# A change to a kernel

A Trainium2 kernel in Tile. Each change is traced through the code before it is run; then its result is given, and at the end why.

## The inputs

From the reference program:

~~~python
D_MODEL = 2048
BATCH = 1
SEQ = 256
DEPTH = 1
N_MEM = 256
MLSTM_WIDTH = D_MODEL // 2
MLSTM_HEADS = 4
MLSTM_HEAD_DIM = MLSTM_WIDTH // MLSTM_HEADS
MLSTM_CHUNK = 64
CONV_WIDTH = 4
ATTN_WIDTH = D_MODEL - MLSTM_WIDTH
ATTN_HEAD_DIM = 128
ATTN_HEADS = ATTN_WIDTH // ATTN_HEAD_DIM
DILATED_PATTERNS = ((128, 1), (512, 4), (2048, 16))
ATTN_BLOCK = 128
REL_BUCKETS = 32
REL_MAX_DISTANCE = 2048
XATTN_HEADS = 4
XATTN_HEAD_DIM = D_MODEL // XATTN_HEADS
FFN_HIDDEN = -(-8 * D_MODEL // (3 * 256)) * 256
DEEPNORM_ALPHA = (2 * DEPTH) ** 0.25
DEEPNORM_BETA = (8 * DEPTH) ** -0.25
LN_EPS = 1e-5
IN_SPLITS = (MLSTM_WIDTH, MLSTM_WIDTH, MLSTM_WIDTH, MLSTM_WIDTH, MLSTM_HEADS, MLSTM_HEADS,
             ATTN_WIDTH, ATTN_WIDTH, ATTN_WIDTH)
IN_WIDTH = sum(IN_SPLITS)
kernel_name = "hymba_mlstm_dilated_attn_deepnorm"
_drawn_inputs = setup_inputs
def setup_inputs(seed: int = 0) -> dict:
    key = jax.random.key(seed)
    ks = jax.random.split(key, 24)
    nrm = lambda k, shape, scale: jax.random.normal(k, shape, jnp.float32) * scale
    beta = DEEPNORM_BETA
    col_scales = (1.0, 1.0, beta, 1.0, 1.0, 1.0, 1.0, 1.0, beta)
    col_scale = jnp.concatenate([jnp.full((n,), s, jnp.float32) for n, s in zip(IN_SPLITS, col_scales)])
    x = nrm(ks[0], (BATCH, SEQ, D_MODEL), 1.0)
    mem = nrm(ks[1], (BATCH, N_MEM, D_MODEL), 1.0)
    w_in = nrm(ks[2], (DEPTH, D_MODEL, IN_WIDTH), D_MODEL ** -0.5) * col_scale
    forget_init = jnp.tile(jnp.linspace(3.0, 6.0, MLSTM_HEADS, dtype=jnp.float32)[None], (DEPTH, 1))
    gate_b = jnp.concatenate([nrm(ks[3], (DEPTH, MLSTM_HEADS), 0.1),
                              forget_init + nrm(ks[4], (DEPTH, MLSTM_HEADS), 0.1)], axis=-1)
    conv_w = nrm(ks[5], (DEPTH, CONV_WIDTH, 2 * MLSTM_WIDTH), CONV_WIDTH ** -0.5)
    conv_b = nrm(ks[6], (DEPTH, 2 * MLSTM_WIDTH), 0.02)
    mh_g = 1.0 + nrm(ks[7], (DEPTH, MLSTM_WIDTH), 0.02)
    rel_bias = nrm(ks[8], (REL_BUCKETS, ATTN_HEADS), 0.5)
    w_out = nrm(ks[9], (DEPTH, D_MODEL, D_MODEL), D_MODEL ** -0.5) * beta
    xq = nrm(ks[10], (DEPTH, D_MODEL, D_MODEL), D_MODEL ** -0.5)
    xk = nrm(ks[11], (DEPTH, D_MODEL, D_MODEL), D_MODEL ** -0.5)
    xv = nrm(ks[12], (DEPTH, D_MODEL, D_MODEL), D_MODEL ** -0.5) * beta
    xo = nrm(ks[13], (DEPTH, D_MODEL, D_MODEL), D_MODEL ** -0.5) * beta
    w1 = nrm(ks[14], (DEPTH, D_MODEL, FFN_HIDDEN), D_MODEL ** -0.5)
    w3 = nrm(ks[15], (DEPTH, D_MODEL, FFN_HIDDEN), D_MODEL ** -0.5)
    w2 = nrm(ks[16], (DEPTH, FFN_HIDDEN, D_MODEL), FFN_HIDDEN ** -0.5) * beta
    ln_g = 1.0 + nrm(ks[17], (DEPTH, 3, D_MODEL), 0.02)
    ln_b = nrm(ks[18], (DEPTH, 3, D_MODEL), 0.02)
    return {"x": x, "mem": mem, "w_in": w_in, "gate_b": gate_b, "conv_w": conv_w, "conv_b": conv_b,
            "mh_g": mh_g, "rel_bias": rel_bias, "w_out": w_out, "xq": xq, "xk": xk, "xv": xv,
            "xo": xo, "w1": w1, "w3": w3, "w2": w2, "ln_g": ln_g, "ln_b": ln_b}
def setup_inputs(seed=0):
    import zlib
    import numpy as np
    out = dict(_drawn_inputs(seed))
    spreads = {}
    factors = {'conv_b': 8.0, 'mh_g': 8.0, 'rel_bias': 3.089}
    for name, (base, spread) in spreads.items():
        noise = np.random.default_rng([zlib.crc32(name.encode()), seed]).standard_normal(out[name].shape)
        drawn = base * np.exp(spread * noise) if base else spread * noise
        out[name] = __import__('jax').numpy.asarray(drawn.astype(out[name].dtype))
    for name, factor in factors.items():
        out[name] = (out[name] * factor).astype(out[name].dtype)
    return out
~~~

## The kernel

This version passes the check below. Parts that the changes do not touch are left out, as marked.

~~~python
import math
from contextlib import ExitStack
import numpy as np
import concourse.bass as bass
import concourse.tile as tile
from concourse import mybir
from concourse._compat import with_exitstack
from concourse.masks import make_identity
F32 = mybir.dt.float32
F32R = mybir.dt.float32r
ACT = mybir.ActivationFunctionType
ALU = mybir.AluOpType
AX = mybir.AxisListType
PSUM = bass.MemoryType.PSUM
DRAM = bass.MemoryType.DRAM
P = 128
D = 2048
S = 256
KT = D // P
FFN = 5632
HT = FFN // P
MH, MD = 4, 256
AH, AD = 8, 128
XH, XD = 4, 512
BUCKETS = 32
MAX_DIST = 2048
ALPHA = 2.0 ** 0.25
EPS = 1e-5
NEG = -1.0e30
U = 2 * S - 1
W = 1024
NSLOT, RAW, SPLIT = 34, 3, 5
LAG, HEAD, POOLED, LAG2 = 6, 8, 5, 8
WARM = 2
SEVENS = (2, 4, 6, 8, 10, 13, 15, 17)
VALUES = (1, 4, 6)
MIXED = (2, 4, 6)
PLANS = {g: [0, 1, (2,), 3, (4,), 5, (6,), 7] for g in range(2, FFN // 256, 2)} | {2: [0, 1, (2,), 3, (4,), 5, 6, 7]}
PLAN_A = [0, 1, 3, (2,), (4,), 5, (6,), 7, (8,), (10,), 9, 11]
# ... lines 40 to 45 stand in the diff
QM, KM, VM, OM, GI, QA, KA, VA = 0, 1024, 2048, 3072, 4096, 4104, 5128, 6152
QK_GROUPS = [QA, KA, QA + 512, KA + 512, QM, KM, QM + 512, KM + 512]
V_GROUPS = [VA, VM, OM]
@with_exitstack
def decoder_layer(ctx: ExitStack, tc: tile.TileContext, A):
    nc = tc.nc
    V, SC, G, T = nc.vector, nc.scalar, nc.gpsimd, nc.tensor
    CONV = V
    const = ctx.enter_context(tc.tile_pool(name="const", bufs=1))
    up = ctx.enter_context(tc.tile_pool(name="up", bufs=1))
    wp = ctx.enter_context(tc.tile_pool(name="wp", bufs=SPLIT))
    small = ctx.enter_context(tc.tile_pool(name="small", bufs=4))
    pg = ctx.enter_context(tc.tile_pool(name="pg", bufs=5, space=PSUM))
    ps = ctx.enter_context(tc.tile_pool(name="ps", bufs=3, space=PSUM))
    dram = ctx.enter_context(tc.tile_pool(name="dram", bufs=1, space=DRAM))
    free_slots = list(range(NSLOT))
    free_halves = []
    held = {}
    def big(name, dt=F32R):
        i = free_slots.pop(0)
        t = up.tile([P, 1024], dt, tag=f"u{i}", name=name)
        held[id(t)] = (i, t)
        return t
    def slot(name):
        if len(free_halves) < 3 and free_slots:
            t = big(name, F32)
            i, _ = held.pop(id(t))
            pair = {"i": i, "free": 2}
            for c in range(2):
                free_halves.append((t[:, c * 512 : (c + 1) * 512], pair))
        t, pair = free_halves.pop(0)
# ... lines 77 to 79 left out
    def free(*tiles):
        for t in tiles:
            where, _ = held.pop(id(t))
            if isinstance(where, int):
                free_slots.append(where)
                continue
            where["free"] += 1
            if where["free"] == 2:
                free_halves[:] = [x for x in free_halves if x[1] is not where]
                free_slots.append(where["i"])
            else:
                free_halves.append((t, where))
    def bank(name):
        return pg.tile([P, 512], F32, tag="g", name=name)
    def sbank(name):
        return ps.tile([P, 512], F32, tag="s", name=name)
    def as_f32(t):
        return t.bitcast(F32)
    latest = {}
    def split(hi, lo, src):
        SC.copy(hi, src)
        latest["lo"] = V.tensor_tensor(out=lo, in0=src, in1=as_f32(hi), op=ALU.subtract).ins
    def upper_part(hi, lo, src):
        SC.copy(hi, src)
        return lambda: V.tensor_tensor(out=lo, in0=src, in1=as_f32(hi), op=ALU.subtract)
    def split_rows(src, name):
        t = big(name)
        split(t[:, :512], t[:, 512:], src)
        return t
    class Operand:
        def __init__(self, name):
            self.name, self.parts, self.mixed = name, {}, {}
        def views(self, j):
            if j not in self.parts:
                self.parts[j] = big(f"{self.name}{j}")
            v = self.parts[j].rearrange("p (s x t) -> p s x t", s=2, x=2)
            return v[:, :, 0], v[:, :, 1]
        def put(self, j, src):
            split(*self.views(j), src.rearrange("p (s t) -> p s t", s=2))
        def mix(self, j, src):
            d = slot(f"{self.name}d{j}")
            a11, a21, a12, a22 = (src[:, i * P : (i + 1) * P] for i in range(4))
            s1, s3, s2, s4 = (d[:, i * P : (i + 1) * P] for i in range(4))
            V.tensor_tensor(out=s1, in0=a21, in1=a22, op=ALU.subtract)
# ... lines 124 to 128 left out
        def mix_again(self, j):
            r = slot(f"{self.name}r{j}")
            hi, lo = (as_f32(v) for v in self.views(j))
            V.tensor_tensor(out=r.rearrange("p (s t) -> p s t", s=2), in0=hi, in1=lo, op=ALU.add)
            self.mix(j, r)
            free(r)
# ... lines 135 to 141 left out
        def free(self, j):
            free(self.parts.pop(j))
            if j in self.mixed:
                free(self.mixed.pop(j))
        def get(self, kt, x, a=0, n=S):
            at = (kt % 2) * 512 + x * S + a
            return self.parts[kt // 2][:, at : at + n]
# ... lines 149 to 158 left out
    def fetch(src, name):
        def get(b):
            w = wp.tile([P, 2, W], F32, tag="w", name=f"{name}w{b}", bufs=RAW)
            nc.sync.dma_start(out=w, in_=src[b])
            return w
        return get
    def fetch_pair(src, name):
        def get(b):
            w = wp.tile([P, 2, W], F32, tag="w", name=f"{name}w{b}", bufs=RAW)
            for c in range(2):
                nc.sync.dma_start(
                    out=w[:, :, c * 512 : (c + 1) * 512],
                    in_=src[c][b // 2][:, b % 2].rearrange("p (s c) -> p s c", s=2),
                )
            return w
        return get
    def plain(get, b, name, kept=()):
# ... lines 176 to 186 left out
    def weights(src, n, name, load=None):
# ... lines 188 to 223 left out
        banks = token_banks(name)
# ... lines 225 to 238 left out
        V.tensor_tensor(out=t2[:, :512], in0=t[:, :512], in1=q[:, 3], op=ALU.add)
        V.tensor_tensor(out=t2[:, 512:], in0=t2[:, :512], in1=q[:, 2], op=ALU.add)
        for to, x, n in (("P1", w[:, 0], 1), (("P2", "P3"), w[:, 1], 2), (("P5", "P7"), t, 2), (("Q6", "Q4"), t2, 2)):
# ... lines 242 to 248 left out
    def gemm_seven(op, get, nkt, name, plan, early, order=None, kept=range(0), last=False, leave=False, between=None):
        order = order or list(range(nkt))
        of = {i: bank(f"{name}{i}") for i in ("P2", "P3", "Q4", "E", "P1")}
        of |= {i: sbank(f"{name}{i}") for i in ("P5", "P7", "Q6")}
        banks = [[of["P2"], of["P3"]], [of["Q4"], of["E"]]]
# ... lines 254 to 259 left out
        def tile_products(m, n, wh, wl, cols=range(2)):
# ... lines 261 to 268 left out
        behind = []
# ... lines 270 to 292 left out
        def rest():
            for c in range(2):
                for n, wh, wl in behind:
                    yield tile_products(1, n, wh, wl, (c,))
            for n, wh, wl in behind:
                free(wh, wl)
                if last and n % 2:
                    op.free(order[n] // 2)
        if leave:
            return banks, rest()
        for _ in rest():
            pass
        return banks
    class Stream:
        def __init__(self, ahead):
            self.ahead, self.tiles, self.work = ahead, [], {}
        def tile(self, prepare, first, second=None):
            self.tiles.append((prepare, first, second))
            return len(self.tiles) - 1
        def at(self, t, place, f, *args):
            self.work.setdefault((t, place), []).append((f, args))
        def run(self):
            waiting = iter(self.tiles)
            def upper():
                tile = next(waiting, None)
                return tile[0]() if tile else lambda: None
            def do(t, place):
                for f, args in self.work.pop((t, place), ()):
                    f(*args)
            for _ in range(self.ahead):
                upper()()
            for t, (_, first, second) in enumerate(self.tiles):
# ... lines 325 to 334 left out
            for t, place in sorted(self.work):
                do(t, place)
    class Group:
        turns = 0
        def __init__(self, stream, op, get, name, plan, order=None, last=False, kept=()):
            self.op, self.get, self.name, self.last, self.kept, self.behind = op, get, name, last, kept, []
            self.order = order or list(range(2 * len(plan)))
            self.begun, self.w, self.of = set(), {}, None
            self.final = [b for b in plan if isinstance(b, int)][-1]
            self.final7 = [b for b in plan if not isinstance(b, int)][-1][0]
            self.begin = len(stream.tiles)
            for step in plan:
                (self.plain if isinstance(step, int) else self.seven)(stream, step)
            self.end = len(stream.tiles) - 1
        def banks(self):
            return [[self.of[i] for i in pair] for pair in (("P2", "P3"), ("Q4", "E"))]
        def product(self, to, lhsT, rhs, end):
            if self.of is None:
                names = ("P2", "P3", "Q4", "E", "P1")
                n = Group.turns % 5
                Group.turns += 1
                self.of = {i: bank(f"{self.name}{i}") for i in names[n:] + names[:n]}
                self.of |= {i: sbank(f"{self.name}{i}") for i in ("P5", "P7", "Q6")}
            T.matmul(self.of[to], lhsT, rhs, start=to not in self.begun, stop=end)
            self.begun.add(to)
        def plain(self, stream, b):
            for i in range(2):
                n, parts = 2 * b + i, []
                def prepare(i=i, n=n, parts=parts):
                    if i == 0:
                        self.w[b] = self.get(b)
                    if n in self.kept:
                        parts += [big(f"{self.name}{x}{n}") for x in "hl"]
                    else:
                        parts += [wp.tile([P, W], F32R, tag=f"w{x}", name=f"{self.name}{x}{n}") for x in "hl"]
                    return upper_part(*parts, self.w[b][:, i])
                def products(m, cols=range(2), n=n, parts=parts):
                    wh, wl = parts
                    xh, xl = (self.op.get(self.order[n], x, m * P, P) for x in (0, 1))
                    to = (("P2", "P3"), ("Q4", "E"))[m]
                    for c in cols:
                        cs = slice(c * 512, (c + 1) * 512)
                        self.product(to[c], xh, wh[:, cs], False)
# ... lines 378 to 383 stand in the diff
                    stream.tile(prepare, lambda p=products: p(0))
                    self.behind.append(lambda c, p=products: p(1, (c,)))
                else:
                    stream.tile(prepare, lambda p=products: p(0), lambda p=products: p(1))
        def seven(self, stream, step):
            (b,) = step
            j, s = self.order[2 * b] // 2, {}
            def into(parts, x, n=2):
                parts += [wp.tile([P, W], F32R, tag=f"w{i}", name=f"{self.name}{i}{b}") for i in "hl"]
                return upper_part(*(p[:, : 512 * n] for p in parts), x[:, : 512 * n])
            def one(parts):
                s["w"], s["t"] = self.get(b), big(f"{self.name}t{b}", F32)
                s["q"] = s["w"].rearrange("p i (c n) -> p (i c) n", c=2)
# ... lines 397 to 401 left out
            def two(parts):
                s["t2"] = big(f"{self.name}s{b}", F32)
                V.tensor_tensor(out=s["t2"][:, :512], in0=s["t"][:, :512], in1=s["q"][:, 3], op=ALU.add)
                return into(parts, s["w"][:, 1])
            def three(parts):
# ... lines 407 to 412 left out
            for prepare, to in ((one, ("P1",)), (two, ("P2", "P3")), (three, ("P5", "P7")), (four, ("Q6", "Q4"))):
                parts = []
                def products(to=to, parts=parts):
                    wh, wl = parts
                    for i, k in enumerate(to):
                        cs = slice(i * 512, (i + 1) * 512)
# ... lines 419 to 422 left out
                    if self.last and "Q4" in to:
                        self.op.free(j)
                t = stream.tile(lambda f=prepare, p=parts: f(p), products)
            if b == self.final7:
                self.first7 = t
    class FeatureGroup:
        def __init__(self, stream, op, src, name, load=None, last=False):
            self.name, self.rows, self.banks, self.t = name, [], [], {}
            self.op, self.src, self.load, self.last, self.w = op, src, load, last, {}
            self.begin = len(stream.tiles)
            for n in range(KT // 2):
# ... lines 434 to 437 left out
            self.end = len(stream.tiles) - 1
            for j in range(2):
                for c in range(2):
                    stream.at(self.end, 2, self.evacuate, j, c)
# ... lines 442 to 449 left out
        def products(self, n, parts):
# ... lines 451 to 453 left out
            order = [(f, s) for f in range(4) for s in range(2)]
            if n == 0:
                order.sort(key=lambda x: x[1])
            for f, s in order:
                kt, cs = 2 * n + s, slice(s * 512 + f * P, s * 512 + (f + 1) * P)
                end, b = kt == KT - 1, self.banks[f]
                T.matmul(b, wh[:, cs], self.op.both(kt), start=kt == 0, stop=end, skip_group_check=True)
                T.matmul(b[:, :S], wl[:, cs], self.op.get(kt, 0), start=False, stop=end, skip_group_check=True)
# ... lines 462 to 472 left out
    def gemm_features(op, src, name, load=None, last=False):
        banks = [bank(f"{name}b{f}") for f in range(4)]
        for n, wh, wl in weights(src, KT // 2, name, load):
            order = [(f, s) for f in range(4) for s in range(2)]
            if n == 0:
                order.sort(key=lambda x: x[1])
            for f, s in order:
                kt, cs = 2 * n + s, slice(s * 512 + f * P, s * 512 + (f + 1) * P)
                end = kt == KT - 1
# ... lines 482 to 488 left out
    def features(banks, name):
# ... lines 490 to 499 left out
    def turned(rows, j, name):
        pt = sbank(name)
        for s in range(2):
            for m in range(2):
                at = (2 * j + s) * P
                T.transpose(pt[:, s * S + m * P : s * S + (m + 1) * P], rows[m][:, at : at + P], ident)
        return pt
    ident = const.tile([P, P], F32, tag="ident", name="ident")
# ... lines 508 to 515 left out
    for _ in range(WARM):
# ... lines 517 to 522 left out
    def bias_table():
# ... lines 524 to 535 left out
        rows = dram.tile([P, AH * U], F32, tag="rows", name="rows")
# ... lines 537 to 551 left out
    yT = Operand("yT")
    class Head:
        def __init__(self, h, operands, pair):
            self.h, self.operands, self.pair = h, operands, pair
        def scores(self):
            q, k, self.v = self.operands()
            sc = self.sc = sbank(f"sc{self.h}")
            T.matmul(sc[:, :256], q[:, P:], k, start=True, stop=True)
            T.matmul(sc[:, 256:384], q[:, :P], k[:, :P], start=True, stop=True)
        def exponents(self):
# ... lines 562 to 566 left out
            st = self.st = small.tile([P, 6], F32, tag="ast", name=f"ast{self.h}")
# ... lines 568 to 573 left out
        def weigh(self):
            e, st = self.e, self.st
            V.reciprocal(st[:, 4:6], st[:, 2:4])
            for i, cs in enumerate((slice(0, 256), slice(256, 384))):
                V.tensor_scalar(
                    out=e[:, cs], in0=e[:, cs], scalar1=st[:, 4 + i : 5 + i], scalar2=None, op0=ALU.mult
                )
        def turn(self):
            e, pt = self.e, sbank(f"pt{self.h}")
            T.transpose(pt[:, 0:128], e[:, 256:384], ident)
            T.transpose(pt[:, 128:256], e[:, 0:128], ident)
            T.transpose(pt[:, 256:384], e[:, 128:256], ident)
            pT = self.pT = slot(f"apT{self.h}")
            SC.copy(pT[:, :384], pt[:, :384])
            free(e)
        def values(self):
            s, pT, v = self.h % 2, self.pT, self.v
            if s == 0:
                self.pair["po"] = sbank(f"po{self.h}")
            o = self.pair["po"][:, s * S : (s + 1) * S]
            T.matmul(o, v[0], pT[:, :256], start=True, stop=False)
            T.matmul(o[:, P:], v[1], pT[:, 256:384], start=False, stop=True)
            free(pT)
        def take(self):
            if self.h % 2:
                yT.put(4 + self.h // 2, self.pair["po"])
        def place(self, t):
            for dt, where, f in (
                (0, 0, self.scores), (0, 3, self.exponents), (1, 4, self.weigh), (3, 0, self.turn),
                (4, 0, self.values), (4, 4, self.take),
            ):
                mix.at(t + dt, where, f)
# ... lines 606 to 653 left out
            cols = self.cols = const.tile([P, 4, MH], F32, tag="cols", name="cols")
# ... lines 655 to 670 left out
        def place(self, t):
            for dt, where, f in (
                (0, 0, self.products), (1, 3, self.logs), (2, 4, self.shift), (4, 3, self.maxima),
                (6, 0, self.columns),
            ):
                mix.at(t + dt, where, f)
            for h in range(MH):
                mix.at(t + 8 + h, 3, self.exponents, h)
    class Convolved:
        def __init__(self, raw, ft, name):
            self.raw, self.ft, self.name = raw, ft, name
# ... lines 682 to 702 left out
        def place(self, t):
            mix.at(t, 4, self.half, 0)
            mix.at(t + 1, 4, self.half, 1)
            mix.at(t + 2, 3, self.tanh)
            mix.at(t + 2, 4, self.gate)
    class Memory:
        def __init__(self, h, q, k):
            self.h, self.q, self.k = h, q, k
# ... lines 711 to 720 left out
        def weigh(self):
            w, e = slot(f"mw{self.h}"), gates.es[self.h]
            V.scalar_tensor_tensor(
                out=w[:, :384], in0=self.sc[:, :384], scalar=MD ** -0.5 / 4.0, in1=e[:, :384],
                op0=ALU.mult, op1=ALU.mult,
            )
            free(e)
            self.w = w
        def values(self):
            h, w = self.h, self.w
            hb, dn = self.hb, self.dn = sbank(f"mh{h}"), sbank(f"md{h}")
            vh = [vm[r][h // 2][:, h % 2 * MD : (h % 2 + 1) * MD] for r in range(2)]
            steps = ((0, 0, 0), (1, 0, S), (1, 1, P))
            for n, (m, r, at) in enumerate(steps):
                for o, x in ((hb[:, m * MD : (m + 1) * MD], vh[r]), (dn[:, m : m + 1], ones)):
                    T.matmul(o, w[:, at : at + P], x, start=n == 0, stop=n != 1, skip_group_check=True)
            free(w)
# ... lines 738 to 764 left out
        def turn(self):
            pt = self.pt = sbank(f"mpt{self.h}")
# ... lines 767 to 773 left out
        def take(self):
            yT.put(self.h, self.pt)
        def place(self, t):
            for dt, where, f in (
                (0, 0, self.scores), (0, 4, self.weigh), (2, 0, self.values), (2, 4, self.norm),
                (3, 3, self.scale), (5, 0, self.turn), (5, 4, self.take),
            ):
                mix.at(t + dt, where, f)
# ... lines 782 to 790 left out
    def add(m, g, banks, scale=ALPHA, cols=range(2)):
        for c in cols:
            t = z[m][2 * g + c]
            V.scalar_tensor_tensor(out=t, in0=t, scalar=scale, in1=banks[m][c], op0=ALU.mult, op1=ALU.add)
    def into_z(g, scale):
# ... lines 796 to 809 left out
    def into_rows(rows, name):
# ... lines 811 to 822 left out
    def whole(rows, banks):
        for m in range(2):
            for c in range(2):
                V.tensor_tensor(out=rows[m][c], in0=rows[m][c], in1=banks[m][c], op=ALU.add)
    class Norm:
        def __init__(self, i, name):
            self.name = name
            self.g, self.b = load_row(A["ln_g"][i], name + "g"), load_row(A["ln_b"][i], name + "b")
            self.st = [small.tile([P, 4, 6], F32, tag=f"lst{m}", name=f"{name}st{m}", bufs=2) for m in range(2)]
        def add(self, m, g, banks, stats=True, scale=ALPHA):
            add(m, g, banks, scale)
            if stats:
                for c in (2 * g, 2 * g + 1):
                    self.stats(m, c)
        def stats(self, m, c):
            V.bn_stats(out=self.st[m][:, c], in_=z[m][c])
        def scales(self, m):
            mv = small.tile([P, 2], F32, tag="lmv", name=f"{self.name}mv{m}")
            V.bn_aggr(out=mv, in_=self.st[m].rearrange("p a b -> p (a b)"))
            r = small.tile([P, 2], F32, tag="lr", name=f"{self.name}r{m}")
            V.tensor_scalar(out=r[:, 0:1], in0=mv[:, 1:2], scalar1=EPS, scalar2=None, op0=ALU.add)
            G.tensor_tensor(out=r[:, 1:2], in0=r[:, 0:1], in1=mhalf, op=ALU.pow)
            return mv[:, 0:1], r[:, 1:2]
        def finish(self, m, stats=False):
# ... lines 847 to 849 left out
            mean, scale = self.scales(m)
# ... lines 851 to 861 left out
        def rest(self):
# ... lines 863 to 870 left out
        def end(self):
            free(*self.g, *self.b)
    def turn(m, t, name):
        pt = sbank(name)
        for i in range(4):
            T.transpose(pt[:, i * P : (i + 1) * P], t[:, i * P : (i + 1) * P], ident)
        return pt
    def scaled(pt, j0, cols, name):
        y = slot(name)
        for i in range(4):
            kt = 2 * j0 + i
            SC.activation(
                y[:, i * P : (i + 1) * P], pt[:, i * P : (i + 1) * P], ACT.Identity,
                scale=cols[:, 0, kt : kt + 1], bias=cols[:, 1, kt : kt + 1],
            )
        return y
    def parts_of(op, j0, m, y):
        for j in range(2):
            hi, lo = (x[:, :, m * P : (m + 1) * P] for x in op.views(j0 + j))
# ... lines 890 to 907 left out
    V.tensor_tensor(out=gw2[:, :, 32:40], in0=gw, in1=as_f32(gw2[:, :, :8]), op=ALU.subtract)
    for j in MIXED_X:
        xT.mix_again(j)
    mix, gates = Stream(4), Gates()
    def rows_group(i, plan, rows):
        group = Group(mix, xT, fetch(A["w_v"][i], f"v{i}"), f"v{i}", plan)
        def whole(m, c):
            r = rows[m][c]
            V.tensor_tensor(out=r, in0=r, in1=group.banks()[m][c], op=ALU.add)
        mix.at(group.first7 + EARLY, 4, lambda: into_rows(rows, f"v{i}r")(group.of))
        for m in range(2):
            for c in range(2):
                mix.at(group.end, 1 + m, whole, m, c)
        return group
    def features_group(i, last=False):
        return FeatureGroup(mix, xT, A["w_qk"][i], f"i{i}", last=last)
    def convolve(group, first, x, *starts):
        out = []
        for j, t in enumerate(starts):
            c = Convolved(lambda j=j: group.rows[j], first + 2 * j, f"{x}{j}")
            c.place(t)
            out.append(c)
        return out
    def heads(h0, qk, c, starts):
        for h, t in zip(range(h0, h0 + 4), starts):
# ... lines 933 to 938 left out
            Head(h, operands, pair).place(t)
            if h % 2:
                mix.at(t + 1, 2, lambda j=h % 4 // 2: free(*qk(j)))
# ... lines 942 to 944 left out
    heads(0, lambda j: (qk0[j], qk0[2 + j]), 0, [i2.begin + ATT + 4 * h for h in range(4)])
    gates.place(i2.begin + GATES)
    i4, i5 = features_group(4), features_group(5)
    heads(4, lambda j: (i2.rows[j], i3.rows[j]), 1, [i4.begin + ATT + 4 * h for h in range(4)])
    q0 = convolve(i4, 0, "q", i5.begin + 1, i5.begin + 4)
    v1 = rows_group(1, PLAN_V[1], vm)
    mix.at(i5.end + ATT + 2, 2, lambda: free(*va[0], *va[1]))
    v2 = rows_group(2, PLAN_V[2], gate)
    def load_gates():
        for c in range(2):
            t = slot(f"mg{c}")
            mg.append(t)
            nc.sync.dma_start(out=t, in_=A["mh_g"][c : c + 1, :].to_broadcast([P, 512]))
    def halve_gates():
        for t in mg:
            V.tensor_scalar(out=t, in0=t, scalar1=0.5, scalar2=None, op0=ALU.mult)
    def gated(m, c):
        t = gate[m][c]
        SC.activation(t, t, ACT.Tanh, scale=0.5)
        V.scalar_tensor_tensor(out=t, in0=t, scalar=1.0, in1=mg[c], op0=ALU.add, op1=ALU.mult)
    mix.at(v1.end, 3, load_gates)
    mix.at(v2.begin + 3, 3, halve_gates)
    i6, i7 = features_group(6), features_group(7, last=True)
    for c in range(2):
        for m in range(2):
            mix.at(i6.begin + c, 4, gated, m, c)
    mix.at(i6.begin + 2, 4, lambda: free(*mg))
    k0 = convolve(i5, 8, "k", v1.begin + 1, i6.begin + 1)
    for h in range(2):
        Memory(h, q0[h], k0[h]).place(i6.begin + MEM + 6 * h)
    memT, kx = Operand("mT"), Operand("kx")
    mem_raw = {}
    def fetch_mem(j):
        mem_raw[j] = slot(f"mTraw{j}")
        nc.sync.dma_start(out=mem_raw[j], in_=A["memT"][j])
    def load_mem(j):
        if j in mem_raw:
            memT.put(j, mem_raw[j])
            free(mem_raw.pop(j))
    for j in range(KT // 2):
        mix.at(i7.begin + MEMT + j, 0, fetch_mem, j)
    def keys_group(g):
        group = FeatureGroup(mix, memT, A["xk"][g], f"xk{g}", load_mem)
        def take(j):
            kx.put(2 * g + j, group.rows[j])
            free(group.rows[j])
        for j in range(2):
            mix.at(group.end + 1 + j, 4, take, j)
        return group
    xk0, xk1 = keys_group(0), keys_group(1)
    q1 = convolve(i6, 4, "q", i7.begin + 1, i7.begin + 4)
# ... lines 996 to 1134 stand in the diff
        if n % 2 == 0:
            w0[n // 2] = f0(n // 2)
        if n < POOLED:
            wh, wl = (wp.tile([P, W], F32R, tag=f"w{x}", name=f"f0{x}{n}") for x in "hl")
        else:
            wh, wl = big(f"f0h{n}"), big(f"f0l{n}")
        SC.copy(wh, w0[n // 2][:, n % 2])
        return wh, wl
    def lower(n):
        wh, wl = head[n]
        V.tensor_tensor(out=wl, in0=w0[n // 2][:, n % 2], in1=as_f32(wh), op=ALU.subtract)
    def normal(m, c):
        y = scaled(turns.pop((m, c)), 2 * c, lt, f"x2y{m}{c}")
        p = list(parts_of(x2, 2 * c, m, y))
        for hi, _, v in p:
            SC.copy(hi, v)
        ys[m, c] = y, p
    def normal_low(m, c):
        y, p = ys.pop((m, c))
        for hi, lo, v in p:
            V.tensor_tensor(out=lo, in0=v, in1=as_f32(hi), op=ALU.subtract)
# ... lines 1156 to 1162 stand in the diff
        for n in ns:
            token_products(x2, banks0, m, n, *head[n], False)
    head, turns, ys = {}, {}, {}
    with tc.manual_schedule(engines={mybir.EngineType.PE, mybir.EngineType.DVE, mybir.EngineType.Activation}):
        for n in range(POOLED):
            head[n] = upper(n)
        for n in range(2):
            lower(n)
        step(6)
        for c in range(2):
            add(0, 1, banks, 1.0, (c,))
            ln.stats(0, 2 + c)
        r0 = ln.scales(0)
        add(1, 1, banks, 1.0, (0,))
        ln.stats(1, 2)
        ln.bare(0, r0)
        lower(2)
        step(3)
        for c in range(3):
            turn_in(0, c)
# ... lines 1183 to 1188 left out
        ln.stats(1, 3)
        r1 = ln.scales(1)
        normal_low(0, 1)
        lower(3)
        ln.bare(1, r1)
# ... lines 1194 to 1196 left out
        turn_in(0, 3)
# ... lines 1198 to 1200 left out
        turn_in(1, 0)
# ... lines 1202 to 1206 left out
        turn_in(1, 1)
# ... lines 1208 to 1215 left out
        turn_in(1, 2)
# ... lines 1217 to 1219 left out
        turn_in(1, 3)
# ... lines 1221 to 1225 left out
    hT = Operand("hT")
# ... lines 1227 to 1229 left out
    class Hidden:
        def __init__(self, j, parts, name, rows=None):
            self.j, self.parts, self.name, self.rows, self.hs, self.pt = j, parts, name, rows, {}, {}
        def gated(self, i, m):
            h = self.hs[i, m] = slot(f"{self.name}h{i}{m}")
            g, u = self.parts(m, i)
            SC.activation(h[:, :256], g, ACT.Silu)
            V.tensor_tensor(out=h[:, :256], in0=h[:, :256], in1=u, op=ALU.mult)
            if self.rows:
                free(self.rows[m][i])
        def turn(self, i):
            pt = self.pt[i] = sbank(f"{self.name}p{i}")
# ... lines 1242 to 1248 left out
        def take(self, i):
            j, pt = self.j + i, self.pt.pop(i)
            if j in SEVENS:
                h = self.hs[i] = slot(f"{self.name}t{i}")
                SC.copy(h, pt)
                hT.put(j, h)
            else:
                hT.put(j, pt)
        def mix(self, i):
# ... lines 1258 to 1267 left out
    def hidden_group(g):
        plan = PLANS[g]
        rows, name = [], f"f{g}"
        group = Group(ffn, x2, fetch_pair(A["w13"][g - 2 : g], name), name, plan, last=g == n - 2)
        def whole(m, c):
            r = rows[m][c]
            V.tensor_tensor(out=r, in0=r, in1=group.banks()[m][c], op=ALU.add)
# ... lines 1275 to 1281 left out
    def second_group(c, name, get, plan, order, scale, norm=None, last=False):
        group = Group(ffn, hT, get, name, plan, order, last)
# ... lines 1284 to 1290 left out
        parts = []
# ... lines 1292 to 1302 left out
    rest = ln.rest()
# ... lines 1304 to 1311 left out
    order = list(range(2 * half, HT))
    nkt = len(order)
    norm = {}
    def start_norm():
        norm["l2"] = Norm(2, "l2")
# ... lines 1317 to 1320 left out
    kept = range(nkt - LAG2, nkt)
# ... lines 1322 to 1325 left out
    with tc.manual_schedule(engines={mybir.EngineType.PE, mybir.EngineType.DVE, mybir.EngineType.Activation}):
        ffn.run()
        ln, banks = norm["l2"], final.banks()
# ... lines 1329 to 1338 left out
def _bucket(dist):
    exact = BUCKETS // 2
    d = np.maximum(dist, 1).astype(np.float32)
    big = exact + (
# ... lines 1343 to 1366 left out
def _layout(i):
    w_in = i["w_in"][0]
    wo, w1, w3 = i["w_out"][0], i["w1"][0], i["w3"][0]
    order = list(range(8, 16)) + list(range(8))
    wo = wo.reshape(KT, P, D)[order].reshape(D, D)
# ... lines 1372 to 1399 left out
def kernel(**inputs):
# ... lines 1401 to 1407 left out
    A = {
        k[3:]: nc.dram_tensor(k, a.shape, mybir.dt.from_np(a.dtype), kind="ExternalInput").ap()
# ... lines 1410 to 1416 left out
~~~

## The check

Each version is built for the chip and then run in the instruction-level simulator with its race detector on. The run must end, and the outputs must be finite and agree with the reference within bounds. A version can fail by a data race, a semaphore race, a deadlock, NaN or inf, wrong values, a read of memory that it has not written, or a refusal by the build. The simulator fills memory that was never written with NaN and refuses most reads of bytes that still belong to an earlier tile. Tile gives a tile its slot at its first write; tiles of one tag take their slots in the order in which the code first writes them, while other ready work may be reordered; a deadlock over slots is found when the kernel is built. The race detector takes semaphore waits and drains, with what follows from them, as order. Queue order serves between TensorE's matmuls and transposes, except in the row-tile case below; on another engine it does not order a compute instruction's write after an earlier compute instruction's read, whatever the distance. It also counts as data races, when nothing orders them, two engines on one PSUM bank and 32-partition quadrant, reads included; two matmuls from different row tiles of one tiling mode into one bank and quadrant; and two Pool instructions in which different Q7 cores both read or both write the same 16 partitions, the cores being counted from each operand's start partition. A wait on an engine's compute instruction covers its earlier compute instructions. Most reads of SBUF or PSUM bytes last written under another tensor's name are refused, padding included.

## Change 1, to the kernel above

~~~diff
--- before.py
+++ after.py
@@ -40,6 +40,16 @@
 MIXED_X = (2, 4, 6)
 PLAN_V = [[0, 1, (2,), 3, (4,), 5, (6,), 7]] * 3
 ATT, GATES, MEM, MEM2, MEMT = 0, 1, 4, 7, -2
+MIXED_Y, PLAN_WO = (5, 7, 1), [0, 2, (1,), (3,), 4, (5,), 6, 7]
+MIXED_O, PLAN_XO = (1, 3, 5), ([0, 2, 4, (1,), (3,), 6, (5,), 7], [0, (1,), 2, (3,), 4, 5, 6, 7])
+PLAN_XV = ([0, 2, (1,), 3, (4,), 5, (6,), 7], [(1,), 0, (4,), 2, (6,), 3, 5, 7])
+MIX_Y, MIX_M, MIX_O, LN0, X1, REST0 = (1, 3, 5), (1, 5, 9), (0, 2, 10), 0, 1, 8
+CROSS = (
+    (1, 4), (2, 4), (4, 0), (4, 3), (4, 4), (5, 4), (6, 4), (7, 0), (7, 4), (9, 0), (9, 4), (10, 0), (10, 4)
+)
+CROSS_LAST = (
+    (0, 4), (0, 4), (2, 0), (2, 3), (1, 4), (3, 3), (3, 4), (4, 0), (4, 4), (6, 0), (6, 4), (7, 0), (7, 4)
+)
 EARLY, GATED, TURN, MIX = 0, 1, 3, 5
 REST = (0, 0, 0, 0, 1, 1, 2, 2, 3, 3, 4, 4, 5, 14, 15, 20, 21)
 MIXING = (0, 0, 22)
@@ -378,6 +388,8 @@
                         self.product(to[c], xh, wl[:, cs], False)
                     for c in cols:
                         self.product(to[c], xl, wh[:, c * 512 : (c + 1) * 512], n == 2 * self.final + 1)
+                    if m and 1 in cols and n in self.kept:
+                        free(*parts)
                     if m and n % 2 and self.last and 1 in cols:
                         self.op.free(self.order[n] // 2)
                 if n in self.kept:
@@ -996,139 +1008,208 @@
     k1 = convolve(i7, 12, "k", xk0.begin + 1, xk0.begin + 4)
     for h in range(2):
         Memory(2 + h, q1[h], k1[h]).place(xk0.begin + MEM2 + 5 * h)
-    lt, lrow, lp = const.tile([P, 2, KT], F32, tag="lt", name="lt"), [], []
+    lts, lrow = const.tile([P, 4, KT], F32, tag="lt", name="lt"), []
+    lt0, lt = lts[:, :2], lts[:, 2:]
     def load_norm():
         lrow.append(slot("lrow"))
-        for i, x in enumerate(("ln_g", "ln_b")):
+        for i in range(4):
             nc.sync.dma_start(
-                out=lrow[0][:KT, i * P : (i + 1) * P], in_=A[x][1].rearrange("c (i p) -> (c i) p", p=P)
+                out=lrow[0][:KT, i * P : (i + 1) * P],
+                in_=A[("ln_g", "ln_b")[i % 2]][i // 2].rearrange("c (i p) -> (c i) p", p=P),
             )
     def turn_norm():
         lp = sbank("ltp")
-        for i in range(2):
+        for i in range(4):
             T.transpose(lp[:, i * KT : (i + 1) * KT], lrow[0][:KT, i * P : (i + 1) * P], ident[:KT, :KT])
-        V.tensor_copy(lt.rearrange("p a k -> p (a k)"), lp[:, : 2 * KT])
+        V.tensor_copy(lts.rearrange("p a k -> p (a k)"), lp[:, : 4 * KT])
         free(lrow[0])
     mix.at(xk0.begin, 3, load_norm)
     mix.at(xk0.begin + 3, 0, turn_norm)
     mix.at(xk1.end, 3, lambda: free(*vm[0], *vm[1], *gate[0], *gate[1]))
-    with tc.manual_schedule(engines={mybir.EngineType.PE, mybir.EngineType.DVE, mybir.EngineType.Activation}):
-        mix.run()
-    free_slots.append(NSLOT)
-    def keys(g):
-        for j, r in enumerate(features(gemm_features(memT, A["xk"][g], f"xk{g}", load_mem), f"xk{g}")):
-            kx.put(2 * g + j, r)
-            free(r)
-    z = [[slot(f"z{m}{c}") for c in range(4)] for m in range(2)]
+    mix.at(xk1.begin, 4, free_slots.append, NSLOT)
+    z, norms = [[None] * 4 for _ in range(2)], {}
+    def load_z():
+        for m in range(2):
+            for c in range(4):
+                if c % 2 == 0:
+                    t = big(f"z{m}{c}", F32)
+                z[m][c] = t[:, c % 2 * 512 : (c % 2 + 1) * 512]
+                nc.sync.dma_start(out=z[m][c], in_=A["x"][m, c])
+    def start_norm(i):
+        norms[i] = Norm(i, f"l{i}")
+    def into_sum(group, g, scale):
+        mix.at(group.first7 + EARLY, 4, lambda: into_z(g, scale)(group.of))
+        if not group.kept:
+            for m in range(2):
+                for c in range(2):
+                    mix.at(group.end, 1 + m, lambda m=m, c=c: add(m, g, group.banks(), 1.0, (c,)))
+    order = list(range(8, 16)) + list(range(8))
+    wo = [
+        Group(mix, yT, fetch(A["w_out"][g], f"wo{g}"), f"wo{g}", PLAN_WO, order, last=g == 1) for g in range(2)
+    ]
+    for g in range(2):
+        into_sum(wo[g], g, ALPHA)
+    for t, j in zip(MIX_Y, MIXED_Y):
+        mix.at(xk1.begin + t, 4, yT.mix_again, j)
+    mix.at(xk1.end, 3, load_z)
+    mix.at(wo[1].begin, 3, start_norm, 0)
+    xk2, xk3 = keys_group(2), keys_group(3)
+    means = {}
+    def scales(m):
+        means[m] = norms[0].scales(m)
+    steps = [(lambda m=m, c=c: norms[0].stats(m, c)) for m in range(2) for c in range(4)]
+    for m in range(2):
+        steps.append(lambda m=m: scales(m))
     for m in range(2):
         for c in range(4):
-            nc.sync.dma_start(out=z[m][c], in_=A["x"][m, c])
-    order = list(range(8, 16)) + list(range(8))
-    ln = Norm(0, "l0")
-    for j in (5, 7):
-        yT.mix_again(j)
-    for g in range(2):
-        get, plan = fetch(A["w_out"][g], f"wo{g}"), [0, 2, (1,), 4, 5, (3,), 6, 7]
-        banks = gemm_seven(yT, get, KT, f"wo{g}", plan, into_z(g, ALPHA), order, last=g == 1)
+            steps.append(
+                lambda m=m, c=c: V.tensor_scalar(
+                    out=z[m][c], in0=z[m][c], scalar1=means[m][0], scalar2=means[m][1],
+                    op0=ALU.subtract, op1=ALU.mult,
+                )
+            )
+    for i, f in enumerate(steps):
+        mix.at(xk2.begin + LN0 + i // 2, 4, f)
+    vx, x1 = [[None] * 4 for _ in range(2)], Operand("x1")
+    def values(g, plan):
+        rows = []
+        group = Group(mix, memT, fetch(A["xv"][g], f"xv{g}"), f"xv{g}", plan, last=g == 1)
+        mix.at(group.first7 + EARLY, 4, lambda: into_rows(rows, f"xv{g}r")(group.of))
+        def whole(m, c):
+            r = vx[m][2 * g + c] = rows[m][c]
+            V.tensor_tensor(out=r, in0=r, in1=group.banks()[m][c], op=ALU.add)
         for m in range(2):
-            ln.add(m, g, banks, stats=False, scale=1.0)
-    keys(2)
-    keys(3)
-    for m in range(2):
-        ln.finish(m, stats=True)
-    ln.end()
-    vx, x1 = [[None] * 4 for _ in range(2)], Operand("x1")
-    to_mix = list(VALUES)
-    def mix_next():
-        if to_mix:
-            with tc.issue_after(latest["lo"]):
-                memT.mix_again(to_mix.pop(0))
-    def values(g, plan, between=None):
-        rows = []
-        get = fetch(A["xv"][g], f"xv{g}")
-        banks = gemm_seven(memT, get, KT, f"xv{g}", plan, into_rows(rows, f"xv{g}r"), last=g == 1, between=between)
-        whole(rows, banks)
-        for m in range(2):
-            vx[m][2 * g : 2 * g + 2] = rows[m]
-    def turn_in():
-        while len(x1.parts) < KT // 2 and 2 * len(memT.parts) + len(x1.parts) <= 10:
-            j = len(x1.parts)
-            x1.put(j, turned([z[m][j // 2] for m in range(2)], j % 2, f"x1p{j}"))
-    one, two, three = VALUES
-    values(0, [0, 2, (one,), 3, (two,), 5, (three,), 7], mix_next)
-    values(1, [(one,), 0, (two,), 2, (three,), 3, 5, 7], turn_in)
+            for c in range(2):
+                mix.at(group.end, 1 + m, whole, m, c)
+        return group
+    xv = [values(g, PLAN_XV[g]) for g in range(2)]
+    for t, j in zip(MIX_M, VALUES):
+        mix.at(xk3.begin + t, 4, memT.mix_again, j)
+    pts = {}
+    def turn_x1(j):
+        pts[j] = turned([z[m][j // 2] for m in range(2)], j % 2, f"x1p{j}")
+    def put_x1(j):
+        pt, y = pts.pop(j), slot(f"x1y{j}")
+        for s in range(2):
+            cs, kt = slice(s * S, (s + 1) * S), 2 * j + s
+            SC.activation(
+                y[:, cs], pt[:, cs], ACT.Identity, scale=lt0[:, 0, kt : kt + 1], bias=lt0[:, 1, kt : kt + 1]
+            )
+        x1.put(j, y)
+        free(y)
+    for j in range(KT // 2):
+        mix.at(xv[1].first7 + X1 + j, 0, turn_x1, j)
+        mix.at(xv[1].first7 + X1 + j, 4, put_x1, j)
+    def rest_of_norm():
+        norms["rest"] = norms[0].rest()
+    for i in range(17):
+        t = xv[1].first7 + X1 + KT // 2 + i * REST0 // 8
+        if i == 0:
+            mix.at(t, 4, rest_of_norm)
+        mix.at(t, 4, lambda: next(norms["rest"], None))
     oT, qx = Operand("oT"), Operand("qx")
     scale = XD ** -0.5
-    def cross(h):
-        sc = sbank(f"xs{h}")
-        for i in range(2):
-            o = sc[:, i * S : (i + 1) * S]
-            for n in range(4):
-                kt = 4 * h + n
-                qh, ql = (qx.get(kt, lo, i * P, P) for lo in (0, 1))
-                kh, kl = kx.get(kt, 0), kx.get(kt, 1)
-                T.matmul(o, qh, kh, start=n == 0, stop=False)
-                T.matmul(o, qh, kl, start=False, stop=False)
-                T.matmul(o, ql, kh, start=False, stop=n == 3)
-        st = small.tile([P, 6], F32, tag="xst", name=f"xst{h}")
-        V.tensor_reduce(
-            out=st[:, 0:2], in_=sc.rearrange("p (i m) -> p i m", i=2), axis=AX.X, op=ALU.max, negate=True
-        )
-        V.tensor_scalar(out=st[:, 0:2], in0=st[:, 0:2], scalar1=scale, scalar2=None, op0=ALU.mult)
-        e_t = slot(f"xe{h}")
-        e = e_t.rearrange("p (i m) -> p i m", i=2)
-        for i in range(2):
-            SC.activation(
-                e[:, i], sc[:, i * S : (i + 1) * S], ACT.Exp, bias=st[:, i : i + 1], scale=scale,
-                accum_out=st[:, 2 + i : 3 + i],
+    class Cross:
+        def __init__(self, h, group):
+            self.h, self.group, self.v, self.po = h, group, [], {}
+        def query(self, j):
+            r = self.group.rows[j]
+            qx.put(2 * self.h + j, r)
+            free(r)
+        def scores(self):
+            h = self.h
+            sc = self.sc = sbank(f"xs{h}")
+            for i in range(2):
+                o = sc[:, i * S : (i + 1) * S]
+                for n in range(4):
+                    kt = 4 * h + n
+                    qh, ql = (qx.get(kt, lo, i * P, P) for lo in (0, 1))
+                    kh, kl = kx.get(kt, 0), kx.get(kt, 1)
+                    T.matmul(o, qh, kh, start=n == 0, stop=False)
+                    T.matmul(o, qh, kl, start=False, stop=False)
+                    T.matmul(o, ql, kh, start=False, stop=n == 3)
+            for j in range(2):
+                qx.free(2 * h + j)
+                kx.free(2 * h + j)
+        def exponents(self):
+            sc, st = self.sc, small.tile([P, 6], F32, tag="xst", name=f"xst{self.h}")
+            self.st, self.e = st, slot(f"xe{self.h}")
+            V.tensor_reduce(
+                out=st[:, 0:2], in_=sc.rearrange("p (i m) -> p i m", i=2), axis=AX.X, op=ALU.max, negate=True
             )
-        V.reciprocal(st[:, 4:6], st[:, 2:4])
-        for i in range(2):
-            V.tensor_scalar(
-                out=e[:, i], in0=e[:, i], scalar1=st[:, 4 + i : 5 + i], scalar2=None, op0=ALU.mult
-            )
-        pt = sbank(f"xp{h}")
-        for m in range(2):
+            V.tensor_scalar(out=st[:, 0:2], in0=st[:, 0:2], scalar1=scale, scalar2=None, op0=ALU.mult)
             for i in range(2):
-                T.transpose(
-                    pt[:, m * S + i * P : m * S + (i + 1) * P], e[:, i, m * P : (m + 1) * P], ident
+                SC.activation(
+                    self.e[:, i * S : (i + 1) * S], sc[:, i * S : (i + 1) * S], ACT.Exp, bias=st[:, i : i + 1],
+                    scale=scale, accum_out=st[:, 2 + i : 3 + i],
                 )
-        pT = split_rows(pt, f"xpT{h}")
-        free(e_t)
-        v = [split_rows(vx[m][h], f"vx{m}{h}") for m in range(2)]
-        free(vx[0][h], vx[1][h])
-        for j in range(2):
-            qx.free(2 * h + j)
-            kx.free(2 * h + j)
-        for j in range(2):
-            po = sbank(f"xo{h}{j}")
+        def weigh(self):
+            st = self.st
+            V.reciprocal(st[:, 4:6], st[:, 2:4])
+            for i in range(2):
+                e = self.e[:, i * S : (i + 1) * S]
+                V.tensor_scalar(out=e, in0=e, scalar1=st[:, 4 + i : 5 + i], scalar2=None, op0=ALU.mult)
+        def value(self, m):
+            self.v.append(split_rows(vx[m][self.h], f"vx{m}{self.h}"))
+            free(vx[m][self.h])
+        def turn(self):
+            pt = self.pt = sbank(f"xp{self.h}")
+            for m in range(2):
+                for i in range(2):
+                    T.transpose(
+                        pt[:, m * S + i * P : m * S + (i + 1) * P],
+                        self.e[:, i * S + m * P : i * S + (m + 1) * P], ident,
+                    )
+            free(self.e)
+        def weights(self):
+            self.pT = split_rows(self.pt, f"xpT{self.h}")
+        def values(self, j):
+            po = self.po[j] = sbank(f"xo{self.h}{j}")
             for s in range(2):
                 o = po[:, s * S : (s + 1) * S]
                 ds = slice((2 * j + s) * P, (2 * j + s + 1) * P)
                 for m in range(2):
-                    vh, vl = (v[m][:, x * 512 : (x + 1) * 512][:, ds] for x in (0, 1))
-                    a, b = (pT[:, x * 512 + m * S : x * 512 + (m + 1) * S] for x in (0, 1))
+                    vh, vl = (self.v[m][:, x * 512 : (x + 1) * 512][:, ds] for x in (0, 1))
+                    a, b = (self.pT[:, x * 512 + m * S : x * 512 + (m + 1) * S] for x in (0, 1))
                     T.matmul(o, vh, a, start=m == 0, stop=False)
                     T.matmul(o, vh, b, start=False, stop=False)
                     T.matmul(o, vl, a, start=False, stop=m == 1)
-            oT.put(2 * h + j, po)
-        free(pT, *v)
+            if j:
+                free(self.pT, *self.v)
+        def take(self, j):
+            oT.put(2 * self.h + j, self.po[j])
+        def place(self, t, steps):
+            for (dt, where), f in zip(
+                steps,
+                (
+                    lambda: self.query(0), lambda: self.query(1), self.scores, self.exponents, lambda: self.value(0),
+                    self.weigh, lambda: self.value(1), self.turn, self.weights, lambda: self.values(0),
+                    lambda: self.take(0), lambda: self.values(1), lambda: self.take(1),
+                ),
+            ):
+                mix.at(t + dt, where, f)
+    xq = [FeatureGroup(mix, x1, A["xq"][h], f"xq{h}", last=h == XH - 1) for h in range(XH)]
     for h in range(XH):
-        for j, r in enumerate(features(gemm_features(x1, A["xq"][h], f"xq{h}", last=h == XH - 1), f"xq{h}")):
-            qx.put(2 * h + j, r)
-            free(r)
-        cross(h)
-    ln = Norm(1, "l1")
-    for j in (1, 3):
-        oT.mix_again(j)
-    plan = [0, 2, (1,), 4, (3,), 5, 6, 7]
-    banks = gemm_seven(oT, fetch(A["xo"][0], "xo0"), KT, "xo0", plan, into_z(0, ALPHA))
+        Cross(h, xq[h]).place(xq[h].end, CROSS if h < XH - 1 else CROSS_LAST)
+    xo = [
+        Group(
+            mix, oT, fetch(A["xo"][g], f"xo{g}"), f"xo{g}", PLAN_XO[g], last=g == 1,
+            kept=range(KT - LAG, KT) if g else (),
+        )
+        for g in range(2)
+    ]
+    for g in range(2):
+        into_sum(xo[g], g, ALPHA)
     for m in range(2):
-        ln.add(m, 0, banks, scale=1.0)
-    plan, kept = [0, (1,), 2, (3,), 4, 5, 6, 7], range(KT - LAG, KT)
-    banks, behind = gemm_seven(
-        oT, fetch(A["xo"][1], "xo1"), KT, "xo1", plan, into_z(1, ALPHA), None, kept, True, leave=True
-    )
+        for c in range(2):
+            mix.at(xo[0].end + 1 + m, 4, lambda m=m, c=c: norms[1].stats(m, c))
+    for t, j in zip(MIX_O, MIXED_O):
+        mix.at(xq[3].begin + t, 4, oT.mix_again, j)
+    mix.at(xq[3].begin, 3, start_norm, 1)
+    with tc.manual_schedule(engines={mybir.EngineType.PE, mybir.EngineType.DVE, mybir.EngineType.Activation}):
+        mix.run()
+    ln, banks = norms[1], xo[1].banks()
+    behind = iter([(lambda f=f, c=c: f(c)) for c in range(2) for f in xo[1].behind])
     x2 = Operand("x2")
     f0, w0 = fetch(A["w13_tokens"], "f0"), {}
     def upper(n):
@@ -1156,7 +1237,7 @@
         free(y)
     def step(n=1):
         for _ in range(n):
-            next(behind, None)
+            next(behind, lambda: None)()
     def turn_in(m, c):
         turns[m, c] = turn(m, z[m][c], f"x2p{m}{c}")
     def head_products(m, *ns):
~~~

### Trace

1. The diff, in its order.
   - New plan constants; `MIXED_O` now holds 5.
   - `Group.plain` frees `parts` of kept tiles.
   - `lt` becomes `lts` [128, 4, 16], with `lt0` and `lt` as views; four loads and four transposes.
   - `NSLOT` joins `free_slots` at `xk1.begin`; z becomes halves of four `big` tiles.
   - wo, xk2, xk3, xv, xq, xo become groups of stream `mix` (tags g, s, w, wh, wl, u*).
   - `Cross` has its steps placed; norm 0 is split into stats, scales, bare scaling and `rest`.
   - `behind` becomes an iterator of callables, and `step` calls them.

2. Kept parts: can they be freed before use? xo1 has `kept=range(10, 16)`, which are blocks 5, 6, 7, all plain in `PLAN_XO[1]`. m=0 runs in the stream; m=1 is deferred per column. The iterator gives six callables with c=0, then six with c=1. The free needs `1 in cols`, so it follows the last read of each. `self.op.free` has the same guard. Twelve steps match the twelve yields of the old `rest()`. The freed slot is reused only by a tile written later in the code.

3. Norm columns. `for i in range(4)` writes `lrow[0][:16, i*128:(i+1)*128]`, all 512 columns, in the order g0, b0, g1, b1. Four transposes write `lp[:, 0:64]`, and the copy takes `: 4 * KT` = 64. `lt0` is planes 0 and 1, `lt` planes 2 and 3, so the later `scaled(..., lt, ...)` still gets norm 1. Every byte read is written under its own name. The growth is 128 bytes.

4. PSUM tag s has three slots, and P5, P7, Q6 hold all of them from their first products until `into_z` or `into_rows` at `first7`, place 4. Does another `sbank` fall inside such a window? PE would then wait on DVE work that waits on later PE work.
   - wo, `[0, 2, (1,), (3,), 4, (5,), 6, 7]`: P5 starts at tile 6; `first7` is 17. Memory 3 starts at xk0.begin+12, so its turn is at xk0.begin+17 = wo0 tile 1, and its take at the same tile, place 4. Before 6.
   - xv0: P5 at tile 6, `first7` 19; nothing else uses s there.
   - xv1: P5 at tile 2, `first7` 15. `turn_x1` starts at `first7 + 1` = 16, place 0, after the fold.
   - xo0: P5 at tile 8. `CROSS_LAST` ends with `values(1)` at xq3.end+7 = xo0 tile 6 and its take at place 4. Before 8.
   - xo1: P5 at tile 4; no other user before the tail.
   No window overlaps.

5. Is each operand written before its product?
   - yT: order sends blocks 0..7 to j = 4, 5, 6, 7, 0, 1, 2, 3. The sevens 1, 3, 5 are j = 5, 7, 1, exactly `MIXED_Y`. Memory 1 takes at i6.begin+15, before the mix of j=1 at xk1.begin+5. Memory 3 writes j=3 at wo0 tile 1, needed at tile 20.
   - memT: `VALUES` is mixed at xk3.begin+1, +5, +9; the last is xv0 tile 1, and j=6 is needed at tile 16.
   - x1: `put_x1(j)` is at xv1 tile 16+j; xq0 starts at tile 22 and its tile n reads j=n. j=7 arrives at 23, needed at 29.
   - oT: j=4 and 5 come at xo0 tiles 0 and 1; the mix of 5 is at xq3.begin+10 = xo0 tile 2; j=4 is read at tile 4. j=6 comes at tile 5, read at 14; j=7 at tile 6, read at 20.
   xo1 uses j=5 as a plain block though it is mixed; `mix_again` works from a separate `slot`, reads hi and lo, and the plain products read `parts`. The unprinted lines of `mix` are not guessed at.

6. z: is it read or scaled out of turn? `load_z` is at xk1.end place 3, registered after the free of vm and gate. Memory 3's `scale` at xk0.begin+15 is the same tile and place, but was registered before that free. wo folds come later. Norm 0 stats begin at xk2.begin, place 4, after the wo1 adds at wo1.end, places 1 and 2. Scales come at +4, bare scaling at +5 to +8, transposes much later. `rest` starts at xv1.first7+9 = tile 24, after the last turn at 23, and the last of 17 calls is at tile 40, inside xq2. xo0 folds into z later still. Stats of norm 1 after xo0 cover c = 0, 1 only; the tail covers 2 and 3.

7. Is the affine part of norm 0 right? x1 gets g and b from `lt0` on ScalarE, which the Trainium skill gives as func(scale * in + bias) with [P, 1] operands. z gets its own through `rest()`, whose body is left out; whether it also frees `g` and `b` is not shown. The 17 calls match the 17 entries of `REST`.

8. Slots. Around wo1 the rough load is memT 8, kx 4, yT 8, mixes 3, z 4, norm rows about 4, seven temporaries up to 4: about 35 of 35, with yT falling. After xv1: kx 8, z 4, rows 4, vx 4, x1 8, about 28. Cross releases qx, kx and vx as oT grows. The total cannot be formed exactly, since `load_row` is left out. Slot reuse follows code order, so a wait points backwards. What holds `u34` before `xk1.begin` is unprinted.

9. Banks of tag g. Each `Group` needs five; xv1 starts with P1, then P2, P3. xv0 releases P1 at `first7` and the other four at its end, places 1 and 2, ahead of xv1's products needing them. In a feature group four banks are evacuated at `end`, place 2. After xo1 the tail adds the m=0 banks while the deferred products finish m=1, as its printed order shows. PSUM bank sharing between engines is guarded by Tile's dependency tracking.

10. Late bindings. Do delayed lambdas see changed names? `steps` and `into_sum` bind m and c by default arguments; `values` and `into_sum` keep g in their own scope; `Cross` uses `self`. `scale` and `order` are rebound by no printed line before `mix.run()`. `z[m][c]` views are not in `held`; no printed line frees them.

11. Cross arithmetic. `turn` reads `self.e[:, i*S + m*P : ...]`, the flat form of the old `e[:, i, m*P:...]`. `query` at end+1 follows the evacuation; in the last group it is at end, place 4, after place 2. v is split before `values`, and `pT`, `v` are freed only when j=1. DVE operands and ScalarE writes have legal memories throughout.

12. No printed line gives a failure. The riskiest new access is the last head's `values(1)` bank against P5, P7, Q6 of xo0; it closes at tile 6 against tile 8. What remains is the slot total and the hidden body of `rest`. The forecast is a pass.

Verdict before the run: it passes the check (chance of passing: 71 in 100).

### Result

The version passed the check.

## Why change 1 passed

A near version read memory that it had not written, or went out of bounds:

~~~text
RuntimeError: Attempt to read data for sbuf tensor l1st0_6129 (id: 894) accessed memory that's partially uninitialized
~~~

From that version to this one (the hunks that bear on the fault; 4 others are left out):

~~~diff
--- before.py
+++ after.py
@@ -1191,4 +1201,7 @@
     for g in range(2):
         into_sum(xo[g], g, ALPHA)
+    for m in range(2):
+        for c in range(2):
+            mix.at(xo[0].end + 1 + m, 4, lambda m=m, c=c: norms[1].stats(m, c))
     for t, j in zip(MIX_O, MIXED_O):
         mix.at(xq[3].begin + t, 4, oT.mix_again, j)
~~~

The pass holds most narrowly at norm 1's statistics. `scales` runs `V.bn_aggr(out=mv, in_=self.st[m].rearrange("p a b -> p (a b)"))`, which reads all four six-float entries of the `[P, 4, 6]` tile. The printed tail writes only two per m: `ln.stats(0, 2 + c)`, `ln.stats(1, 2)` and `ln.stats(1, 3)`.

Entries 0 and 1 must come from the xo0 half. The removed code wrote them by `ln.add(m, 0, banks, scale=1.0)`, where `stats=True` is the default. `into_sum` calls plain `add`, which writes none.

The added line `mix.at(xo[0].end + 1 + m, 4, lambda m=m, c=c: norms[1].stats(m, c))` restores them. It comes after the folds at `xo[0].end`, places 1 and 2, and after `start_norm` at `xq[3].begin`.

The near version lacks that loop. Its message names `l1st0`, m=0's statistics tile, as "partially uninitialized": 12 of its 24 floats per partition had no writer. The message does not name the reading instruction; it is likely the `bn_aggr` in `ln.scales(0)`, the first aggregation in the tail.

The deciding rule is the check's refusal of a read of unwritten bytes, shown by the message; the missing writer follows from the code. On a chip the near version would likely aggregate stale bytes into wrong scales (not run).

The trace in hindsight. The forecast was right. Step 6 decided it: "Stats of norm 1 after xo0 cover c = 0, 1 only; the tail covers 2 and 3", which makes four entries. It never tied this to `bn_aggr` reading the whole tile, and step 12 ranked the last head's `values(1)` bank as riskiest instead, so the real risk was closed in passing.



The pass shows, for the checker, that the slots suffice, which step 8 could only put at about 35 of 35, and that the hidden body of `rest` leaves the outputs within bounds; it shows neither the exact slot total nor whether `rest` frees `g` and `b`, which step 7 left open. Step 8 rested on the unprinted `load_row`, and step 4's claim that nothing else uses tag s rests partly on the left-out `FeatureGroup` lines.

To carry over. When a helper that both adds and takes statistics is replaced by a plain add in a new schedule, count the entries of the statistics tile that still have a writer before the aggregation reads all of them.
